# A change to a kernel

A Trainium2 kernel in raw Bass. Each change is traced through the code before it is run; then its result is given, and at the end why.

## The inputs

From the reference program:

~~~python
D_MODEL = 1024
BATCH = 1
SEQ = 1024
DEPTH = 2
DEC_BATCH = 8
DEC_SEQ = 4
PAST_LEN = 8192
PAGE_SIZE = 128
N_META = 16
N_A_LAYERS = (DEPTH + 1) // 2
N_C_LAYERS = DEPTH // 2
EPS = 1e-6
M_HEADS = 4
M_DK = 256
M_DV = 256
M_WIDTH = M_HEADS * M_DV
M_CHUNK = 64
LRU_WIDTH = 1024
LRU_BLOCKS = 8
LRU_BS = LRU_WIDTH // LRU_BLOCKS
CONV_W = 4
LRU_C = 8.0
G_HEADS = 4
G_DK = 256
G_DV = 512
G_KW = G_HEADS * G_DK
G_VW = G_HEADS * G_DV
G_RANK = 16
G_TAU = 16.0
G_CHUNK = 64
EVEN_SPLITS = (M_HEADS * M_DK, M_HEADS * M_DK, M_WIDTH, M_WIDTH, M_HEADS, M_HEADS, M_WIDTH, LRU_WIDTH, LRU_WIDTH)
EVEN_IN = sum(EVEN_SPLITS)
EVEN_OUT = M_WIDTH + LRU_WIDTH
ODD_SPLITS = (G_KW, G_KW, G_VW, G_VW, G_RANK)
ODD_IN = sum(ODD_SPLITS)
kernel_name = 'hybrid_mlstm_rglru_gla_step'
F32 = jnp.float32
~~~

The reference program's inputs, by name, type and shape:

~~~text
x_prompt: float32 [1, 1024, 1024]
x_sample: float32 [8, 4, 1024]
state_mlstm_C: float32 [1, 8, 4, 256, 256]
state_mlstm_n: float32 [1, 8, 4, 256]
state_mlstm_m: float32 [1, 8, 4]
state_rglru_h: float32 [1, 8, 1024]
state_rglru_conv: float32 [1, 8, 3, 1024]
state_gla_S: float32 [1, 8, 4, 256, 512]
meta_tokens: float32 [16, 1024]
pre_norm_a: float32 [1, 1024]
post_norm_a: float32 [1, 1024]
w_in_a: float32 [1, 1024, 7176]
w_out_a: float32 [1, 2048, 1024]
mlstm_b_i: float32 [1, 4]
mlstm_b_f: float32 [1, 4]
mlstm_norm: float32 [1, 1024]
conv_w: float32 [1, 4, 1024]
conv_b: float32 [1, 1024]
lru_w_a: float32 [1, 8, 128, 128]
lru_b_a: float32 [1, 1024]
lru_w_x: float32 [1, 8, 128, 128]
lru_b_x: float32 [1, 1024]
lru_lambda: float32 [1, 1024]
pre_norm_c: float32 [1, 1024]
post_norm_c: float32 [1, 1024]
w_in_c: float32 [1, 1024, 6160]
w_out_c: float32 [1, 2048, 1024]
gla_alpha_up: float32 [1, 16, 1024]
gla_alpha_b: float32 [1, 1024]
gla_norm: float32 [1, 2048]
~~~

## The kernel

This version passes the check below. Parts that the changes do not touch are left out, as marked.

~~~python
from contextlib import ExitStack
import concourse.bass as bass
from concourse import mybir
P = 128
D = 1024
KT = D // P
NP_TOK = 1040
NSEQ, SLEN = 8, 4
T = NP_TOK + NSEQ * SLEN
NC = 9
LAST = T - 8 * P
TAIL = NP_TOK - 8 * P
NS = NSEQ * SLEN
K3 = 3 * NS
LOWK = 80
KH, HC = KT // 2, T // 2
TC = 358
TP = 3 * TC
H = 4
DK = 256
# ... lines 21 to 27 left out
C_V0 = 17
# ... lines 29 to 33 left out
V_MNORM, V_GNORM = 80, 88
V_ALPHAB = 104
V_GATEB = 112
# ... lines 37 to 46 left out
    a.ps = lambda name, shape: ctx.enter_context(nc.psum_tensor(name, shape, F32))
    a.sems = []
    def sem(name):
        a.sems.append(nc.alloc_semaphore(name=name))
        return a.sems[-1]
    a.sem = sem
# ... lines 53 to 57 left out
def linker(eng, sem, base=0):
    k = [0]
    def link(ins):
        k[0] += 1
        ins.then_inc(sem, 1)
        eng.wait_ge(sem, base + k[0])
    link.count = lambda: k[0]
    return link
class Constants:
    def __init__(self, S, a, vecs_d):
        self.S, self.vecs_d = S, vecs_d
        self.made = S.a.sem("const_made")
        self.loaded = S.a.sem("const_loaded")
        self.small = S.a.sem("const_small_made")
        self.chain_a = S.a.sem("vec_act_chain")
        self.chain_d = S.a.sem("vec_dve_chain")
        self.e, self.w, self.z, self.z2, self.p, self.m = (a.sb(f"vec_{n}", [P, 8]) for n in ("e", "w", "z", "z2", "p", "m"))
        self.lam = S.vecs[:, V_LAM:V_LAM + 8]
# ... lines 76 to 78 left out
        S, link = self.S, linker(pool, self.made)
        link(pool.memset(S.ident[:], 0.0))
        link(pool.affine_select(out=S.ident[:], in_=S.ident[:], compare_op=ALU.not_equal, fill=1.0,
                                base=0, pattern=[[-1, P]], channel_multiplier=1))
    def gpsimd_late(self, pool):
        S, link = self.S, linker(pool, self.made, 2)
        link(pool.memset(S.sel[:], 0.0))
        link(pool.affine_select(out=S.sel[:], in_=S.sel[:], compare_op=ALU.not_equal, fill=1.0,
                                base=0, pattern=[[-1, H], [0, P]], channel_multiplier=1))
# ... lines 88 to 96 left out
        link = linker(act, self.chain_a)
# ... lines 98 to 101 left out
        S = self.S
# ... lines 103 to 107 left out
        S, e, z, z2, p, m = self.S, self.e, self.z, self.z2, self.p, self.m
        link = linker(dve, self.chain_d)
# ... lines 110 to 120 left out
        link(dve.scalar_tensor_tensor(out=z[:], in0=p[:], scalar=2.0, in1=m[:], op0=ALU.mult, op1=ALU.add))
        dve.tensor_scalar(S.derived[:, 0, :], z[:], 8.0, None, ALU.mult)
        dve.tensor_scalar(S.derived[:, 1, :], z[:], -8.0, None, ALU.mult)
def stage_norm(nc, S, G, name, x_d, gcol, vecs_d, here):
    with ExitStack() as ctx:
        a = make_alloc(nc, ctx)
        NX = 4
# ... lines 128 to 132 left out
        loaded = [S.a.sem(f"{name}_x_loaded{s}") for s in range(NX)]
        rstd_ready = S.a.sem(f"{name}_rstd_ready")
        act_chain = S.a.sem(f"{name}_act_chain")
# ... lines 136 to 151 left out
        with nc.Block() as block:
            @block.sync
            def _(sp):
                def load(i, u):
                    c = NX * i + u
                    rows = LAST if isinstance(c, int) and c == 8 else P
                    if later(i, 1):
                        sp.wait_ge(xn_ready, c - NX + 1)
                    sp.dma_start(xin[u][0:rows, :], x_d[bass.ds(c * P, rows), :]).then_inc(loaded[u], 16)
# ... lines 161 to 251 left out
            def _(pe):
# ... lines 253 to 273 left out
                pe.wait_ge(lo_ready, NC)
# ... lines 275 to 282 stand in the diff
        self.ps = a.ps(f"{name}_ps", [P, 8, 512])
# ... lines 284 to 286 left out
        self.gemm_done = S.a.sem(f"{name}_gemm_done")
        self.cleared = S.a.sem(f"{name}_pad_cleared")
        self.psum_free = [S.a.sem(f"{name}_psum_free{s}") for s in range(2)]
    def bank(self, s):
        return self.ps[:, 3 * s:3 * s + 3, 0:TC]
# ... lines 292 to 298 stand in the diff
        if not (isinstance(n, int) and n < 2):
            act.wait_ge(self.gemm_done, n - 1)
        act.activation(self.hi[s][:], self.raw[s][:], ACT.Copy).then_inc(self.w_hi_ready, 1)
    def split_lo(self, dve, n, s):
        dve.wait_ge(self.w_hi_ready, n + 1)
        dve.tensor_tensor(self.lo[s][:], self.raw[s][:], self.hi[s][:].bitcast(F32), ALU.subtract
                          ).then_inc(self.w_lo_ready, 1)
    def passes(self, s):
        return (self.hi[s], self.S.XT_hi), (self.hi[s], self.S.XT_lo), (self.lo[s], self.S.XT_hi)
    def products(self, pe, n, s, half, hooks):
# ... lines 309 to 319 left out
    def products_of_tile_0(self, pe, t, half):
        if t == 0:
            pe.wait_ge(self.w_lo_ready, 1)
        if t == 2:
            pe.wait_ge(self.cleared, 2)
        for k in range(KH * half, KH * half + KH):
            for j, (w, x) in enumerate(self.passes(0)):
                ins = pe.matmul(self.ps[:, t, 0:TC], w[:, k, :], x[:, k, t * TC:(t + 1) * TC],
                                start=(k == 0 and j == 0), stop=(k == KT - 1 and j == 2))
        if t == 2 and half == 1:
            ins.then_inc(self.gemm_done, 1)
class HalfProducts:
    def __init__(self, S, G, a, at, name, first, tiles, temps, spilled, before):
        self.tiles = tiles
        self.S, self.G, self.first, self.temps, self.spilled, self.before = S, G, first, temps, spilled, before
        self.sums = a.sb(f"{name}_w_sums", [P, 3, KH, P])
        self.s_hi = a.sb(f"{name}_w_sums_hi", [P, 3, KH, P], F32R)
        self.s_lo = a.sb(f"{name}_w_sums_lo", [P, 3, KH, P], F32R)
        self.t_hi = {i: at.sb(f"{name}_t{i}_hi", [P, KH, HC], F32R) for i in (1, 2, 4)}
        self.t_lo = {i: at.sb(f"{name}_t{i}_lo", [P, KH, HC], F32R) for i in (1, 2, 4)}
        sem = S.a.sem
        self.loaded = [sem(f"{name}_half_w_loaded{s}") for s in range(2)]
        self.chain = sem(f"{name}_w_sums_chain")
        self.summed = sem(f"{name}_w_sums_ready")
        self.upper_hi, self.upper_ready = sem(f"{name}_upper_hi_ready"), sem(f"{name}_upper_ready")
        self.sums_hi, self.sums_ready = sem(f"{name}_sums_hi_ready"), sem(f"{name}_sums_split")
# ... lines 346 to 349 left out
        self.done, self.copied, self.added = sem(f"{name}_product_done"), sem(f"{name}_product_copied"), sem(f"{name}_product_added")
    def tokens(self, i, lo):
        S = self.S
# ... lines 353 to 361 left out
    def load(self, sp, p, s):
        if p:
            sp.wait_ge((self.upper_ready, self.lower_ready)[s], p)
            sp.wait_ge(self.summed, p)
            sp.wait_ge(self.loaded[s], 16 * p)
        else:
# ... lines 368 to 386 stand in the diff
            act.wait_ge(self.done, self.at(p - 1, 2))
        else:
            act.wait_ge(self.G.gemm_done, self.first)
        act.activation(self.G.hi[0][:], self.G.raw[0][:], ACT.Copy).then_inc(self.upper_hi, 1)
# ... lines 391 to 393 left out
    def split_sums_hi(self, act, p):
        act.wait_ge(self.summed, p + 1)
        if p:
            act.wait_ge(self.done, self.at(p - 1, 3))
        act.activation(self.s_hi[:], self.sums[:], ACT.Copy).then_inc(self.sums_hi, 1)
    def split_sums_lo(self, dve, p):
        dve.wait_ge(self.sums_hi, p + 1)
        dve.tensor_tensor(self.s_lo[:], self.sums[:], self.s_hi[:].bitcast(F32), ALU.subtract).then_inc(self.sums_ready, 1)
    def split_lower_hi(self, act, p):
# ... lines 403 to 407 left out
        act.activation(self.G.hi[1][:], self.G.raw[1][:], ACT.Copy).then_inc(self.lower_hi, 1)
    def split_lower_lo(self, dve, p):
        dve.wait_ge(self.lower_hi, p + 1)
        dve.tensor_tensor(self.G.lo[1][:], self.G.raw[1][:], self.G.hi[1][:].bitcast(F32), ALU.subtract).then_inc(self.lower_ready, 1)
    def order(self, p):
        return "1265374" if p else "5412637"
    def at(self, p, product):
        return 7 * p + self.order(p).index(str(product)) + 1
    def out(self, p, product):
        s = (self.at(p, product) + 1) % 4
        return self.G.ps[:, 2 * s:2 * s + 2, 0:HC // 2]
    def wait_read(self, eng, p, product):
        copied = {1: 3 + p} if p else {5: 1, 4: 2, 1: 3}
        added = {6: 1, 2: 2, 5: 3, 3: 4, 7: 6, 4: 7} if p else {6: 1, 2: 4, 3: 5, 7: 7}
        if product in copied:
            eng.wait_ge(self.copied, copied[product])
        else:
            eng.wait_ge(self.added, 7 * p + added[product])
    def product(self, pe, p, product):
        w, t = {1: ("A11", "B11"), 2: ("A12", "B21"), 3: (2, "B22"), 4: ("A22", 4), 5: (0, 1), 6: (1, 2), 7: ("S3", 3)}[product]
        bank = self.out(p, product)
        passes = [(self.weights(w, lo_w), self.tokens(t, lo_t)) for lo_w, lo_t in ((0, 0), (0, 1), (1, 0))]
        for half in range(2):
            cols = slice(half * HC // 2, (half + 1) * HC // 2)
            for k in range(KH):
                for j, (a, b) in enumerate(passes):
# ... lines 434 to 442 stand in the diff
                self.wait_read(pe, (q - 4) // 7, int(self.order((q - 4) // 7)[(q - 4) % 7]))
            if name in "12":
                pe.wait_ge(self.upper_ready, p + 1)
            elif name in "563":
                pe.wait_ge(self.sums_ready, p + 1)
            else:
                pe.wait_ge(self.lower_ready, p + 1)
            if p == 0:
                pe.wait_ge(self.t_used, 2 * KH)
# ... lines 452 to 464 left out
        ta, tb, hi, lo = self.temps[0], self.temps[1], self.S.XT_hi[:].bitcast(F32), self.S.XT_lo[:].bitcast(F32)
# ... lines 466 to 479 left out
        ta, tb = self.temps[0:2]
        return ((1, ta),) if i % 2 == 0 else ((2, tb), (4, ta))
    def t_his(self, act, i):
        k = i // 2
        for m, (u, x) in enumerate(self.t_made(i)):
            act.wait_ge(self.t_sum, 3 * k + i % 2 + m + 1)
            act.activation(self.t_hi[u][:, k, :], x, ACT.Copy).then_inc(self.t_hi_ready, 1)
# ... lines 487 to 507 left out
    def t3_lows(self, dve):
# ... lines 509 to 515 left out
        dve.sem_inc(self.t_ready, 1)
    def copies(self, act, p, upper, lower):
        if p == 0:
            act.wait_ge(self.spilled[1], 32 * self.before)
            self.copy(act, p, 5, lower[1])
# ... lines 521 to 527 stand in the diff
        if p:
            self.split_lower_lo(dve, p)
            dve.wait_ge(self.copied, 3 + p)
            dve.wait_ge(self.spilled[1], 32 * (self.before + p))
            self.add(dve, p, 6, lower[0], upper[0], 0)
            self.add(dve, p, 2, upper[0], upper[0], 1)
# ... lines 534 to 542 stand in the diff
            dve.wait_ge(self.copied, 3)
            self.add(dve, p, 6, upper[1], upper[0], 0)
            into(lower[1], upper[1], 1)
            into(lower[0], upper[1], 1)
# ... lines 547 to 553 stand in the diff
            self.split_sums_lo(dve, p + 1)
        between()
        if p:
            self.add(dve, p, 4, lower[0], lower[0], 6)
    def ready(self, p):
        return 7 * p + 4 if p else 5, 7 * p + 7
# ... lines 560 to 563 left out
def stage_project_a(nc, S, G, lru_w_d, conv0_d, h0_d, scr_d, lru_d, row_d, m0_d, out_conv_p, out_conv_s, out_h_p, out_h_s, out_m, w_out, load_first_head, gain_d):
    with ExitStack() as ctx:
        a = make_alloc(nc, ctx)
        stage = [a.sb(f"pa_stage{s}", [P, 3, TC]) for s in range(2)]
        flat = [s[:].rearrange("p a b -> p (a b)") for s in stage]
# ... lines 569 to 573 left out
        par = a.sb("pa_scalars", [P, 4])
# ... lines 575 to 578 left out
        temps = S.head[:, 0:3 * HC].rearrange("p (k t) -> p k t", t=HC)
# ... lines 580 to 591 left out
        sig = la.sb("pa_sigmoid", [P, 3, TC])
# ... lines 593 to 599 left out
        gates, rows = room[:, 0:TP], room[:, TP:TP + T]
        xf, ab, lf, bb, mm = (room[0:4, TP + (1 + k) * T:TP + (2 + k) * T] for k in range(5))
        sem = S.a.sem
# ... lines 603 to 613 left out
        cleared = sem("pa_cleared")
# ... lines 615 to 619 left out
        lru_spilled = sem("pa_lru_spilled")
# ... lines 621 to 624 left out
        spilled = S.spilled
# ... lines 626 to 631 left out
        final = [sem(f"pa_{x}_tile_ready") for x in ("upper", "lower")]
        z_read = sem("pa_z_sigmoid_read")
        HP = HalfProducts(S, G, a, a, "pa", A_PAIRS0, [A_TILE[kind] + 2 * h for kind in A_KINDS for h in range(H)], tuple(temps[:, k, :] for k in range(3)) + (room[:, 7 * T + 2:7 * T + 2 + HC],), spilled, 4)
# ... lines 635 to 642 left out
        NPAIR = 16
        def kind_of(p):
            return A_KINDS[p // 4], p % 4
        def halves(buf):
            return [buf[:, m * HC:(m + 1) * HC].rearrange("p (a b) -> p a b", b=HC // 2) for m in range(2)]
        upper, lower = halves(flat[0]), halves(flat[1])
# ... lines 649 to 715 left out
        with nc.Block() as block:
# ... lines 717 to 728 left out
                def pair(i, first):
                    if not first:
                        sp.wait_ge(lru_gemm, 3 * i)
                    sp.dma_start(lru_w[:], lru_w_d[bass.ds(i, 1), :, :, :].rearrange("o i m j -> i (o m) j")
                                 ).then_inc(lru_w_in, 16)
                    G.load(sp, 2 * i + 3, 1)
                    G.load(sp, 2 * i + 4, 0)
                    if not first:
                        spill_lru(i - 1)
# ... lines 738 to 740 left out
                def spill(ready, count, s, head, slot_in_head):
                    sp.wait_ge(ready, count)
                    dst = scr_d[0:8, bass.ds(head, 1), :, slot_in_head, :].rearrange("c o p t -> p (o c) t")
                    sp.dma_start(dst, flat[s][:, 0:8 * P].rearrange("p (c t) -> p c t", t=P)).then_inc(spilled[s], 16)
                    sp.dma_start(scr_d[8, bass.ds(head, 1), :, slot_in_head, 0:LAST].rearrange("o p t -> (o p) t"),
                                 flat[s][:, 8 * P:T]).then_inc(spilled[s], 16)
# ... lines 747 to 890 left out
            def _(dve):
# ... lines 892 to 939 left out
                def gate(i):
                    dve.wait_ge(silu_ready, i + 1)
                    if not (isinstance(i, int) and i == 0):
                        dve.wait_ge(lru_out_ready, i)
                    dve.tensor_tensor(silu[:], G.bank(0), sig[:], ALU.mult).then_inc(G.psum_free[0], 1)
                    G.split_lo(dve, 2 * i + 4, 0)
                    dve.wait_ge(logs_ready, i + 1)
                    dve.tensor_tensor(lv[:], lv[:], gr_e[:, 0:T], ALU.subtract).then_inc(root_log, 1)
# ... lines 948 to 960 left out
                for k in range(6):
# ... lines 962 to 964 left out
                    else:
# ... lines 966 to 972 stand in the diff
                HP.split_lower_lo(dve, 0)
                HP.split_upper_lo(dve, 0)
                HP.t3_lows(dve)
                def z_gate(p, m):
                    kind, h = kind_of(p)
# ... lines 978 to 988 left out
            @block.gpsimd
            def _(pool):
# ... lines 991 to 996 stand in the diff
                    def go():
# ... lines 998 to 1009 left out
                def pair(i, hooks):
                    G.products(pe, 2 * i + 1, 1, i, hooks)
                    G.products(pe, 2 * i + 2, 0, i + 1, {})
# ... lines 1013 to 1030 left out
    def __init__(self, S, a, name, w_d, list):
        tiles = len(list)
        self.rows = a.sb(name, [P, tiles, D])
        self.w_d, self.list, self.tiles = w_d, list, tiles
        self.loaded = S.a.sem(f"{name}_in")
    def load(self, sp, pair, done=None):
        sp.dma_start(self.rows[:, bass.ds(2 * pair, 2), :],
                     self.w_d[:, bass.ds(self.list[2 * pair], 2), :]).then_inc(self.loaded if done is None else done, 16)
# ... lines 1039 to 1041 left out
        self.S, self.x_d, self.y_d = S, x_d, y_d
        self.early, self.late, self.order = early, late, order
# ... lines 1044 to 1051 left out
        sem = S.a.sem
# ... lines 1053 to 1134 left out
        self.S, self.x_d, self.y_d = S, x_d, y_d
        self.early, self.late, self.order = early, late, order
# ... lines 1137 to 1144 left out
        sem = S.a.sem
# ... lines 1146 to 1310 left out
        sem = S.a.sem
# ... lines 1312 to 1319 left out
    def load(self, sp):
        sp.dma_start(self.hin, self.scr_d[0, 0, :, 0:8, :]).then_inc(self.hin_in, 16)
        if self.row_d is not None:
            sp.dma_start(self.row, self.row_d[0:1, 0:P].to_broadcast([P, P])).then_inc(self.hin_in, 16)
        sp.dma_start(self.samples, self.scr_d[8, 0, :, 0:8, TAIL:LAST]).then_inc(self.samples_in, 16)
        if self.row_d is not None:
            sp.dma_start(self.z, self.scr_d[0, 0, :, 8:10, :]).then_inc(self.z_in, 16)
def stage_mix_a(nc, S, scr_d, lru_d, row_d, w_early, w_late, post_d, x_d, y_d, c0_d, out_cp, out_cs, first, gain_d):
    with ExitStack() as ctx:
        a = make_alloc(nc, ctx)
        sem = S.a.sem
# ... lines 1331 to 1371 left out
        ps = a.ps("ma_ps", [P, 8, 512])
# ... lines 1373 to 1380 left out
        v_ready = sem("ma_v_ready")
# ... lines 1382 to 1442 left out
        with nc.Block() as block:
# ... lines 1444 to 1903 left out
            def _(pool):
# ... lines 1905 to 1945 left out
                for n in range(NSTEP):
# ... lines 1947 to 1951 left out
                    if n + 1 < H:
# ... lines 1953 to 1960 stand in the diff
        stage = [a.sb(f"pc_stage{s}", [P, 3, TC]) for s in range(2)]
        flat = [s[:].rearrange("p a b -> p (a b)") for s in stage]
        alow = S.alow
        a_up = a.sb("pc_a_up", [LOWK, 8, P], F32R)
        sig = S.head[:, 0:T]
        room = w_out.rows[:].rearrange("p t d -> p (t d)")
        used = [TP]
# ... lines 1968 to 1982 stand in the diff
        a_up_in = sem("pc_a_up_in")
        a_up_hi = sem("pc_a_up_hi_ready")
        a_up_split = sem("pc_a_up_split")
        lg_done = sem("pc_log_gate_done")
        lg_read = sem("pc_log_gate_read")
        act_chain = sem("pc_act_chain")
        soft_ready = sem("pc_softplus_ready")
        par_ready = sem("pc_bias_ready")
        dve_chain = sem("pc_dve_chain")
# ... lines 1992 to 2006 stand in the diff
        def seqs(buf):
# ... lines 2008 to 2010 left out
        with nc.Block() as block:
            @block.sync
            def _(sp):
                def spill(ready, count, s, head, f):
                    sp.wait_ge(ready, count)
                    dst = scr_d[0:8, bass.ds(head, 1), :, f, :].rearrange("c o p t -> p (o c) t")
                    sp.dma_start(dst, flat[s][:, 0:8 * P].rearrange("p (c t) -> p c t", t=P)).then_inc(spilled[s], 16)
                    sp.dma_start(scr_d[8, bass.ds(head, 1), :, f, 0:LAST].rearrange("o p t -> (o p) t"),
                                 flat[s][:, 8 * P:T]).then_inc(spilled[s], 16)
                sp.wait_ge(stack_cleared, 2)
# ... lines 2021 to 2056 stand in the diff
            @block.scalar
            def _(act):
                act.preload_act_table_set('natural_log_exp_and_others')
                act.wait_ge(G.gemm_done, 1)
# ... lines 2061 to 2063 left out
                act.wait_ge(alow_ready, 1)
                act.activation(alow[64:80, :], alow[0:16, :].bitcast(F32), ACT.Copy).then_inc(alow_split, 1)
# ... lines 2066 to 2128 stand in the diff
                dve.wait_ge(alow_split, 2)
                dve.sem_inc(G.psum_free[0], 1)
                dve.wait_ge(a_up_hi, 1)
                dve.tensor_tensor(a_up[64:80, :, :], a_up_raw[64:80, :, :], a_up[64:80, :, :].bitcast(F32), ALU.subtract
                                  ).then_inc(a_up_split, 1)
# ... lines 2134 to 2149 stand in the diff
                    link(dve.tensor_tensor(gt[:, 0:7], gt[:, 0:7], chunked(bsum)[:, 1:8, P // 2 - 1], ALU.add))
                    dve.tensor_copy(gt[:, 8:9], bsum[:, NP_TOK - 1:NP_TOK])
                    dve.tensor_copy(gt[:, 9:17], seqs(bsum)[:, :, SLEN - 1])
                    link(dve.tensor_copy(mid[:], chunked(bsum)[:, :, P // 2 - 1]))
                    assert link.count() == K
# ... lines 2155 to 2201 stand in the diff
                    def go():
                        if t == 0:
# ... lines 2204 to 2206 left out
                            else:
                                pe.wait_ge(lg_read, 3 * i)
                        if t == 2:
                            pe.wait_ge(lg_read, 3 * i + 1)
# ... lines 2211 to 2226 stand in the diff
        sem = S.a.sem
        O = OutRing(S, a, "mc", w_early, w_late, list(range(16)), 1, x_d, y_d)
# ... lines 2229 to 2253 left out
        ps = a.ps("mc_ps", [P, 8, 512])
# ... lines 2255 to 2257 left out
        v_ready = sem("mc_v_hi_ready")
# ... lines 2259 to 2263 left out
        added = sem("mc_state_added")
# ... lines 2265 to 2792 left out
def build_program(nc, io):
    with ExitStack() as ctx:
        S = Names()
        S.a = make_alloc(nc, ctx)
        sb = S.a.sb
        S.vecs = sb("vecs", [P, NVEC])
        S.eps = sb("eps", [P, 1])
        S.tiny = sb("tiny", [P, 1])
        S.ident = sb("ident", [P, P])
        S.mask_one = sb("mask_one", [P, P])
        S.next = sb("next_squares_and_roots", [P, 36])
# ... lines 2804 to 2835 left out
        with ExitStack() as cctx:
# ... lines 2837 to 2847 left out
            with ExitStack() as xctx:
                xa = make_alloc(nc, xctx)
# ... lines 2850 to 2856 stand in the diff
            raw_rows.close()
# ... lines 2858 to 2875 left out
    alow = none.copy()
# ... lines 2877 to 2881 left out
    vecs = [_features(i["pre_norm_a"][0], 8), _features(i["pre_norm_c"][0], 8)]
# ... lines 2883 to 2894 left out
        "w_c": _tiles(i["w_in_c"][0], np.concatenate(ccols)),
# ... lines 2896 to 2920 left out
    pc, pn = c_state(o["c_p"])
# ... lines 2922 to 2938 left out
    io = {k: nc.dram_tensor("in_" + k, v.shape, F32, kind="ExternalInput").ap() for k, v in arrays.items()}
    for k, shape in OUTS.items():
        io[k] = nc.dram_tensor("out_" + k, shape, F32, kind="ExternalOutput").ap()
# ... lines 2942 to 2944 left out
~~~

## The check

Each version is built for the chip and then run in the instruction-level simulator with its race detector on. The run must end, and the outputs must be finite and agree with the reference within bounds. A version can fail by a data race, a semaphore race, a deadlock, NaN or inf, wrong values, a read of memory that it has not written, or a refusal by the build. The simulator fills memory that was never written with NaN and refuses most reads of bytes that still belong to an earlier tile. The race detector takes semaphore waits and drains, with what follows from them, as order. Queue order serves between TensorE's matmuls and transposes, except in the row-tile case below; on another engine it does not order a compute instruction's write after an earlier compute instruction's read, whatever the distance. It also counts as data races, when nothing orders them, two engines on one PSUM bank and 32-partition quadrant, reads included; two matmuls from different row tiles of one tiling mode into one bank and quadrant; and two Pool instructions in which different Q7 cores both read or both write the same 16 partitions, the cores being counted from each operand's start partition. A wait on an engine's compute instruction covers its earlier compute instructions. Most reads of SBUF or PSUM bytes last written under another tensor's name are refused, padding included.

## Change 1, to the kernel above

~~~diff
--- before.py
+++ after.py
@@ -275,8 +275,8 @@
                 G.products_of_tile_0(pe, 2, 0)
                 G.products_of_tile_0(pe, 2, 1)
 class Projection:
-    def __init__(self, S, a, name, w_d):
-        self.S, self.w_d = S, w_d
+    def __init__(self, S, a, name, w_d, skip=0):
+        self.S, self.w_d, self.skip = S, w_d, skip
         self.raw = [a.sb(f"{name}_w_raw{s}", [P, KT, P]) for s in range(2)]
         self.hi = [a.sb(f"{name}_w_hi{s}", [P, KT, P], F32R) for s in range(2)]
         self.lo = [a.sb(f"{name}_w_lo{s}", [P, KT, P], F32R) for s in range(2)]
@@ -292,7 +292,8 @@
     def load(self, sp, n, s):
         if not (isinstance(n, int) and n < 2):
             sp.wait_ge(self.w_lo_ready, n - 1)
-        sp.dma_start(self.raw[s][:], self.w_d[bass.ds(n, 1), :, :, :].rearrange("o p k f -> p (o k) f")
+        tile = n + self.skip if self.skip and n else n
+        sp.dma_start(self.raw[s][:], self.w_d[bass.ds(tile, 1), :, :, :].rearrange("o p k f -> p (o k) f")
                      ).then_inc(self.w_loaded[s], 16)
     def split_hi(self, act, n, s, half):
         act.wait_ge(self.w_loaded[s], 16 * half + 16)
@@ -368,19 +369,19 @@
             sp.wait_ge(self.G.w_lo_ready, self.first - s)
             sp.wait_ge(self.G.w_loaded[s], 16 * ((self.first + 1) // 2 - s))
         sp.dma_start(self.G.raw[s][:], self.G.w_d[self.tiles[p] + s]).then_inc(self.loaded[s], 16)
-    def sum_weights(self, dve, p):
+    def sum_weights(self, pool, p):
         for s in range(2):
-            dve.wait_ge(self.loaded[s], 16 * p + 16)
+            pool.wait_ge(self.loaded[s], 16 * p + 16)
         if p:
-            dve.wait_ge(self.sums_ready, p)
+            pool.wait_ge(self.sums_ready, p)
         up, low = self.G.raw
         s = self.sums
-        dve.tensor_tensor(s[:, 0, :, :], low[:, 0:KH, :], low[:, KH:KT, :], ALU.add).then_inc(self.chain, 1)
-        dve.wait_ge(self.chain, 2 * p + 1)
-        dve.tensor_tensor(s[:, 1, :, :], s[:, 0, :, :], up[:, 0:KH, :], ALU.subtract).then_inc(self.chain, 1)
-        dve.tensor_tensor(low[:, 0:KH, :], up[:, 0:KH, :], low[:, 0:KH, :], ALU.subtract)
-        dve.wait_ge(self.chain, 2 * p + 2)
-        dve.tensor_tensor(s[:, 2, :, :], up[:, KH:KT, :], s[:, 1, :, :], ALU.subtract).then_inc(self.summed, 1)
+        pool.tensor_tensor(s[:, 0, :, :], low[:, 0:KH, :], low[:, KH:KT, :], ALU.add).then_inc(self.chain, 1)
+        pool.wait_ge(self.chain, 2 * p + 1)
+        pool.tensor_tensor(s[:, 1, :, :], s[:, 0, :, :], up[:, 0:KH, :], ALU.subtract).then_inc(self.chain, 1)
+        pool.tensor_tensor(low[:, 0:KH, :], up[:, 0:KH, :], low[:, 0:KH, :], ALU.subtract)
+        pool.wait_ge(self.chain, 2 * p + 2)
+        pool.tensor_tensor(s[:, 2, :, :], up[:, KH:KT, :], s[:, 1, :, :], ALU.subtract).then_inc(self.summed, 1)
     def split_upper_hi(self, act, p):
         act.wait_ge(self.loaded[0], 16 * p + 16)
         if p:
@@ -434,9 +435,11 @@
                     ins = pe.matmul(bank[:, half, :], a[:, k, :], b[:, k, cols], start=(k == 0 and j == 0),
                                     stop=(k == KH - 1 and j == 2))
         ins.then_inc(self.done, 1)
-    def products(self, pe, p):
+    def products(self, pe, p, hook=None):
         for i, name in enumerate(self.order(p)):
             q = 7 * p + i
+            if i == 1 and hook:
+                hook()
             if q == 2:
                 pe.wait_ge(self.G.psum_free[0], (self.first + 1) // 2)
             if q >= 4:
@@ -521,7 +524,7 @@
             self.copy(act, p, 4, lower[0])
         act.wait_ge(self.spilled[0], 32 * (self.before + p))
         self.copy(act, p, 1, upper[0])
-    def sums_of(self, dve, p, upper, lower, more, between):
+    def sums_of(self, dve, p, upper, lower, more, between, middle=lambda: None):
         def into(x, y, after):
             dve.wait_ge(self.added, after)
             dve.tensor_tensor(x, x, y, ALU.add).then_inc(self.added, 1)
@@ -534,9 +537,8 @@
             if more:
                 self.split_upper_lo(dve, p + 1)
             self.add(dve, p, 5, lower[1], lower[0], 1)
+            middle()
             self.add(dve, p, 3, upper[1], lower[1], 3)
-            if more:
-                self.sum_weights(dve, p + 1)
             self.add(dve, p, 7, lower[1], lower[1], 4)
             self.add(dve, p, 7, lower[0], lower[0], 3)
         else:
@@ -547,7 +549,6 @@
             self.add(dve, p, 2, upper[0], upper[0], 1)
             self.split_upper_lo(dve, p + 1)
             self.add(dve, p, 3, upper[1], lower[1], 3)
-            self.sum_weights(dve, p + 1)
             self.add(dve, p, 7, lower[1], lower[1], 5)
             self.add(dve, p, 7, lower[0], lower[0], 3)
         if more:
@@ -966,7 +967,6 @@
                         for i in range(2 * k - 4, 2 * k - 2):
                             HP.t_sums(dve, i)
                             HP.t_lows(dve, i)
-                HP.sum_weights(dve, 0)
                 HP.t3_sum(dve, 0)
                 HP.t3_sum(dve, 1)
                 HP.split_sums_lo(dve, 0)
@@ -991,6 +991,9 @@
                 with pool.Fori(0, 8) as i:
                     pool.wait_ge(gates_ready, 3 * i + 3)
                     pool.tensor_tensor(gi_e[:, 0:T], gi_e[:, 0:T], xc[:, 0:T], ALU.mult).then_inc(ixc_ready, 1)
+                pool.wait_ge(lru_spilled, 32 * 8)
+                for p in range(NPAIR):
+                    HP.sum_weights(pool, p)
             @block.tensor
             def _(pe):
                 def gate_round(i, t):
@@ -1953,8 +1956,10 @@
                         O.split_w_lo_pool(pool, n + 1)
         return O.w_low[:, 0:8, :].bitcast(F32)
 A_POOL_LINKS = 13
-C_TILE = [C_V0 + 16 + 2 * p for p in range(8)] + [C_V0 + 2 * p for p in range(8)]
-C_SPILLED = [32 * (8 + 8 + 2 * h + 2) for h in range(H)]
+C_PLAIN = 6
+GR = 216
+C_TILE = [1 + 2 * p for p in range(8)] + [C_V0 + 16 + 2 * p for p in range(8)] + [C_V0 + C_PLAIN + 2 * p for p in range(5)]
+C_SPILLED = [32 * (3 + pairs) for pairs in (10, 17, 19, 21)]
 def stage_project_c(nc, S, G, a_up_d, scr_d, w_out, load_first_head):
     with ExitStack() as ctx:
         a = make_alloc(nc, ctx)
@@ -1968,15 +1973,13 @@
         def borrow(n):
             used[0] += n
             return room[:, used[0] - n:used[0]]
-        xg, ab, bsum, eqf, ekf = (borrow(n) for n in (TP, TP, T, TP, TP))
-        eq, ek = (e.rearrange("p (a b) -> p a b", b=TC) for e in (eqf, ekf))
+        xg, ab, bsum, eqf, ekf = (borrow(n) for n in (5 * GR, 5 * GR, T, T, T))
         a_up_raw = borrow(8 * P)[0:LOWK, :].rearrange("p (i o) -> p i o", o=P)
         ta, tb, tc, td = (borrow(HC) for _ in range(4))
         gt = a.sb("pc_group_sum", [P, 17])
         par = a.sb("pc_bias", [P, 1])
         mid = a.sb("pc_mid", [P, 8])
         sem = S.a.sem
-        cleared = sem("pc_cleared")
         alow_ready = sem("pc_alow_ready")
         alow_split = sem("pc_alow_split")
         stack_cleared = sem("pc_stack_cleared")
@@ -1992,15 +1995,18 @@
         cent_ready = sem("pc_centred_ready")
         exps_ready = sem("pc_exps_ready")
         qk_ready = sem("pc_qk_ready")
+        v_ready = sem("pc_plain_v_ready")
         sig_ready = sem("pc_sigmoid_ready")
         sig_read = sem("pc_sigmoid_read")
         u_ready = sem("pc_upper_tile_ready")
         l_ready = sem("pc_lower_tile_ready")
         spilled = S.spilled
-        HP = HalfProducts(S, G, a, a, "pc", C_V0, C_TILE, (ta, tb, tc, td), spilled, 8)
-        NPAIR = 16
-        def head_of(p):
-            return p < 8, p % 8 // 2, 2 * (p % 2)
+        HP = HalfProducts(S, G, a, a, "pc", C_PLAIN + 1, C_TILE, (ta, tb, tc, td), spilled, C_PLAIN // 2)
+        NPAIR = 21
+        def kind_of(p):
+            if p < 16:
+                return ("qk", "gated")[p // 8], p % 8 // 2, p % 2
+            return "v", (C_PLAIN + 2 * (p - 16)) // 4, (C_PLAIN + 2 * (p - 16)) % 4
         def halves(buf):
             return [buf[:, m * HC:(m + 1) * HC].rearrange("p (a b) -> p a b", b=HC // 2) for m in range(2)]
         upper, lower = halves(flat[0]), halves(flat[1])
@@ -2021,36 +2027,36 @@
                 for g in (0, 32, 64):
                     sp.dma_start(a_up_raw[g:g + 16, :, :], a_up_d).then_inc(a_up_in, 16)
                 G.load(sp, 2, 0)
-                def pair(i):
-                    n, h, d = 2 * i + 1, i // 2, i % 2
-                    if i < 7:
+                for i in range(C_PLAIN // 2):
+                    n = 2 * i + 1
+                    if n + 2 < C_PLAIN:
                         G.load(sp, n + 2, 1)
                         G.load(sp, n + 3, 0)
                     else:
                         HP.load(sp, 0, 1)
                         HP.load(sp, 0, 0)
-                    if i:
-                        spill(qk_ready, 2 * i, 0, (i - 1) // 2, 2 + (i - 1) % 2)
-                    spill(qk_ready, 2 * i + 1, 1, h, d)
-                for i in range(8):
-                    pair(i)
-                spill(qk_ready, 16, 0, 3, 3)
+                    for m in (n, n + 1):
+                        spill(v_ready, m, m % 2, (m - 1) // 4, 4 + (m - 1) % 4)
                 for p in range(NPAIR):
-                    gated, h, d = head_of(p)
+                    kind, h, d = kind_of(p)
                     if p + 1 < NPAIR:
                         for s in range(2):
                             HP.load(sp, p + 1, s)
-                    if 1 <= p <= w_out.tiles // 2:
+                    if 9 <= p < 9 + w_out.tiles // 2:
+                        sp.wait_ge(qk_ready, 16)
                         sp.wait_ge(HP.t_ready, 1)
-                        w_out.load(sp, p - 1)
+                        w_out.load(sp, p - 9)
                     if p == NPAIR - 2:
                         sp.wait_ge(sig_read, 16)
                         for s in range(2):
                             sp.wait_ge(spilled[s], C_SPILLED[0])
                         load_first_head(sp)
-                    if gated:
-                        spill(u_ready, p + 1, 0, h, 8 + d)
-                        spill(l_ready, p + 1, 1, h, 9 + d)
+                    if kind == "qk":
+                        spill(qk_ready, 2 * p + 1, 0, h, d)
+                        spill(qk_ready, 2 * p + 2, 1, h, 2 + d)
+                    elif kind == "gated":
+                        spill(u_ready, p - 7, 0, h, 8 + 2 * d)
+                        spill(l_ready, p - 7, 1, h, 9 + 2 * d)
                     else:
                         spill(HP.added, HP.ready(p)[0], 0, h, 4 + d)
                         spill(HP.added, HP.ready(p)[1], 1, h, 5 + d)
@@ -2066,63 +2072,91 @@
                 act.wait_ge(a_up_in, 48)
                 act.activation(a_up[:], a_up_raw[:], ACT.Copy).then_inc(a_up_hi, 1)
                 G.split_hi(act, 2, 0, 1)
-                def pair(i):
-                    n, first = 2 * i + 1, i == 0
-                    link = linker(act, act_chain, i)
+                def soft(i):
                     act.wait_ge(par_ready, i + 1)
-                    for t in range(3):
-                        act.wait_ge(lg_done, 3 * i + t + 1)
-                        act.activation(ab[:, t * TC:(t + 1) * TC], G.ps[:, 6 + t % 2, 0:TC], ACT.Abs, bias=par[:])
-                        act.activation(xg[:, t * TC:(t + 1) * TC], G.ps[:, 6 + t % 2, 0:TC], ACT.Identity, bias=par[:]
-                                       ).then_inc(lg_read, 1)
-                    act.wait_ge(lg_read, 3 * i + 3)
-                    link(act.activation(ab, ab, ACT.Exp, scale=-1.0))
-                    act.activation(ab, ab, ACT.Ln, bias=1.0).then_inc(soft_ready, 1)
-                    HP.t_his(act, i)
-                    if i < 7:
-                        G.split_hi(act, n + 2, 1, i + 1)
+                    act.wait_ge(cent_ready, i)
+                    if i < 2:
+                        for t in range(3):
+                            act.wait_ge(lg_done, 3 * i + t + 1)
+                            act.activation(ab[:, t * TC:(t + 1) * TC], G.ps[:, 6 + t % 2, 0:TC], ACT.Abs, bias=par[:])
+                            act.activation(xg[:, t * TC:(t + 1) * TC], G.ps[:, 6 + t % 2, 0:TC], ACT.Identity, bias=par[:]
+                                           ).then_inc(lg_read, 1)
                     else:
-                        HP.split_sums_hi(act, 0)
+                        act.wait_ge(lg_done, i + 5)
+                        rows = G.ps[:, 0:5, HC // 2:HC // 2 + GR]
+                        act.activation(ab.rearrange("p (a b) -> p a b", b=GR), rows, ACT.Abs, bias=par[:])
+                        act.activation(xg.rearrange("p (a b) -> p a b", b=GR), rows, ACT.Identity, bias=par[:]).then_inc(lg_read, 1)
+                    act.wait_ge(lg_read, 3 * i + 3 if i < 2 else i + 5)
+                    act.activation(ab[:, 0:T], ab[:, 0:T], ACT.Exp, scale=-1.0).then_inc(act_chain, 1)
+                    act.wait_ge(act_chain, i + 1)
+                    act.activation(ab[:, 0:T], ab[:, 0:T], ACT.Ln, bias=1.0).then_inc(soft_ready, 1)
+                def exps(i):
                     act.wait_ge(cent_ready, i + 1)
-                    if not first:
+                    if i:
                         act.wait_ge(qk_ready, 2 * i)
-                    act.activation(eqf[:, 0:T], bsum, ACT.Exp, scale=1.0 / 16)
+                    act.activation(eqf, bsum, ACT.Exp, scale=1.0 / 16)
                     act.activation(S.gf[:, i, :], gt[:], ACT.Exp, scale=1.0 / 16)
-                    act.activation(ekf[:, 0:T], bsum, ACT.Exp, scale=-1.0 / 16).then_inc(exps_ready, 1)
-                    if i < 7:
-                        G.split_hi(act, n + 3, 0, i + 2)
-                for i in range(8):
-                    pair(i)
+                    act.activation(ekf, bsum, ACT.Exp, scale=-1.0 / 16).then_inc(exps_ready, 1)
+                def v_tile(n):
+                    s = n % 2
+                    act.wait_ge(G.gemm_done, n + 1)
+                    if n >= 3:
+                        act.wait_ge(spilled[s], 32 * ((n - 1) // 2))
+                    act.activation(stage[s][:], G.bank(s), ACT.Copy).then_inc(v_ready, 1)
+                    act.wait_ge(v_ready, n)
+                    act.sem_inc(G.psum_free[s], 1)
+                    if n + 2 <= C_PLAIN:
+                        G.split_hi(act, n + 2, s, (n + 2) // 2)
+                HP.t_his(act, 0)
+                HP.t_his(act, 1)
+                soft(0)
+                v_tile(1)
+                exps(0)
+                HP.t_his(act, 2)
+                HP.t_his(act, 3)
+                v_tile(2)
+                soft(1)
+                HP.t_his(act, 4)
+                v_tile(3)
+                HP.t_his(act, 5)
+                HP.t_his(act, 6)
+                v_tile(4)
+                HP.t_his(act, 7)
+                HP.split_sums_hi(act, 0)
+                v_tile(5)
                 HP.split_lower_hi(act, 0)
                 HP.split_upper_hi(act, 0)
+                v_tile(6)
                 HP.t3_his(act)
-                act.preload_act_table_set('sigmoid_and_others')
                 def sigmoid(p, m, x):
                     act.wait_ge(HP.added, HP.ready(p)[m])
-                    act.wait_ge(sig_read, 2 * p + m)
+                    act.wait_ge(sig_read, 2 * (p - 8) + m)
                     act.activation(sig, x[:, 0:T], ACT.Sigmoid).then_inc(sig_ready, 1)
                 for p in range(NPAIR):
-                    gated, h, d = head_of(p)
+                    kind, h, d = kind_of(p)
                     if p == 8:
+                        act.preload_act_table_set('sigmoid_and_others')
+                    if p == 16:
                         act.preload_act_table_set('natural_log_exp_and_others')
+                    if 1 <= p < 8:
+                        exps(p)
                     HP.copies(act, p, upper, lower)
                     if p + 1 < NPAIR:
                         HP.split_upper_hi(act, p + 1)
+                    if 1 <= p < 7:
+                        soft(p + 1)
                     if p + 1 < NPAIR:
                         HP.split_sums_hi(act, p + 1)
-                    if gated:
+                    if kind == "gated":
                         sigmoid(p, 0, flat[0])
                     if p + 1 < NPAIR:
                         HP.split_lower_hi(act, p + 1)
-                    if gated:
+                    if kind == "gated":
                         sigmoid(p, 1, flat[1])
             @block.vector
             def _(dve):
                 dve.memset(a_up_raw, 0.0).then_inc(stack_cleared, 1)
                 dve.memset(alow[:].bitcast(F32), 0.0).then_inc(stack_cleared, 1)
-                dve.memset(eqf[:, T:TP], 0.0).then_inc(cleared, 1)
-                dve.memset(ekf[:, T:TP], 0.0).then_inc(cleared, 1)
-                dve.wait_ge(cleared, 2)
                 dve.wait_ge(alow_ready, 1)
                 dve.tensor_tensor(alow[32:48, :].rearrange("p (a b) -> p a b", b=TC), G.ps[0:16, 0:3, 0:TC],
                                   alow[0:16, :].bitcast(F32).rearrange("p (a b) -> p a b", b=TC), ALU.subtract).then_inc(alow_split, 1)
@@ -2134,16 +2168,12 @@
                 G.split_lo(dve, 2, 0)
                 dve.tensor_copy(par[:], S.vecs[:, V_ALPHAB:V_ALPHAB + 1]).then_inc(par_ready, 1)
                 K = 5
-                def pair(i):
-                    n, first = 2 * i + 1, i == 0
+                def chain(i):
                     link = linker(dve, dve_chain, K * i)
-                    HP.t_sums(dve, i)
-                    if i == 7:
-                        HP.sum_weights(dve, 0)
                     dve.wait_ge(soft_ready, i + 1)
                     link(dve.scalar_tensor_tensor(out=xg[:, 0:T], in0=xg[:, 0:T], scalar=0.0, in1=ab[:, 0:T],
                                                   op0=ALU.min, op1=ALU.subtract))
-                    if not first:
+                    if i:
                         dve.wait_ge(exps_ready, i)
                     link(dve.tensor_tensor_scan(bsum, S.reset[:], xg[:, 0:T], 0.0, ALU.mult, ALU.add))
                     link(dve.tensor_tensor(gt[:, 0:8], chunked(bsum)[:, :, P - 1], chunked(bsum)[:, :, P // 2 - 1], ALU.subtract))
@@ -2155,47 +2185,61 @@
                     dve.tensor_tensor(chunked(bsum), chunked(bsum), mid[:].unsqueeze(2).to_broadcast([P, 8, P]), ALU.subtract
                                       ).then_inc(cent_ready, 1)
                     dve.tensor_copy(par[:], S.vecs[:, V_ALPHAB + 1 + i:V_ALPHAB + 2 + i]).then_inc(par_ready, 1)
-                    if i < 7:
-                        G.split_lo(dve, n + 2, 1)
-                    else:
-                        HP.split_sums_lo(dve, 0)
-                    dve.wait_ge(exps_ready, i + 1)
-                    dve.wait_ge(G.gemm_done, n + 1)
-                    if not first:
-                        dve.wait_ge(spilled[1], 32 * i)
-                    dve.scalar_tensor_tensor(out=stage[1][:], in0=G.bank(1), scalar=DK ** -0.5, in1=eq,
-                                             op0=ALU.mult, op1=ALU.mult).then_inc(qk_ready, 1)
-                    dve.wait_ge(qk_ready, 2 * i + 1)
-                    dve.sem_inc(G.psum_free[1], 1)
+                def token_sums(i):
+                    HP.t_sums(dve, i)
                     HP.t_lows(dve, i)
-                    if i == 7:
-                        HP.split_lower_lo(dve, 0)
-                        HP.t3_sum(dve, 0)
-                        HP.t3_sum(dve, 1)
-                    dve.wait_ge(G.gemm_done, n + 2)
-                    if not first:
-                        dve.wait_ge(spilled[0], 32 * i)
-                    dve.tensor_tensor(stage[0][:], G.bank(0), ek, ALU.mult).then_inc(qk_ready, 1)
-                    dve.wait_ge(qk_ready, 2 * i + 2)
-                    dve.sem_inc(G.psum_free[0], 1)
-                    if i < 7:
-                        G.split_lo(dve, n + 3, 0)
-                for i in range(8):
-                    pair(i)
+                token_sums(0)
+                token_sums(1)
+                chain(0)
+                G.split_lo(dve, 3, 1)
+                token_sums(2)
+                token_sums(3)
+                G.split_lo(dve, 4, 0)
+                token_sums(4)
+                chain(1)
+                G.split_lo(dve, 5, 1)
+                token_sums(5)
+                token_sums(6)
+                G.split_lo(dve, 6, 0)
+                token_sums(7)
+                HP.t3_sum(dve, 0)
+                HP.t3_sum(dve, 1)
+                HP.split_sums_lo(dve, 0)
+                HP.split_lower_lo(dve, 0)
                 HP.split_upper_lo(dve, 0)
                 HP.t3_lows(dve)
-                def gate(p, m, x):
-                    gated, h, d = head_of(p)
-                    dve.wait_ge(sig_ready, 2 * p + m + 1)
-                    e = V_GNORM + 4 * h + d + m
-                    dve.scalar_tensor_tensor(out=x[:, 0:T], in0=x[:, 0:T], scalar=S.vecs[:, e:e + 1], in1=sig,
+                def decay(p, m):
+                    dve.wait_ge(exps_ready, p + 1)
+                    dve.wait_ge(HP.added, HP.ready(p)[m])
+                    x = flat[m][:, 0:T]
+                    if m == 0:
+                        ins = dve.scalar_tensor_tensor(out=x, in0=x, scalar=DK ** -0.5, in1=eqf, op0=ALU.mult, op1=ALU.mult)
+                    else:
+                        ins = dve.tensor_tensor(x, x, ekf, ALU.mult)
+                    ins.then_inc(qk_ready, 1)
+                def gate(p, m):
+                    q, h, d = p - 8, kind_of(p)[1], kind_of(p)[2]
+                    dve.wait_ge(sig_ready, 2 * q + m + 1)
+                    e = V_GNORM + 4 * h + 2 * d + m
+                    x = flat[m][:, 0:T]
+                    dve.scalar_tensor_tensor(out=x, in0=x, scalar=S.vecs[:, e:e + 1], in1=sig,
                                              op0=ALU.mult, op1=ALU.mult).then_inc((u_ready, l_ready)[m], 1)
-                    dve.wait_ge((u_ready, l_ready)[m], p + 1)
+                    dve.wait_ge((u_ready, l_ready)[m], q + 1)
                     dve.sem_inc(sig_read, 1)
+                def finish(p, m):
+                    if kind_of(p)[0] == "qk":
+                        decay(p, m)
+                    elif kind_of(p)[0] == "gated":
+                        gate(p, m)
                 for p in range(NPAIR):
-                    if p and head_of(p - 1)[0]:
-                        gate(p - 1, 1, flat[1])
-                    HP.sums_of(dve, p, upper, lower, p + 1 < NPAIR, (lambda: gate(p, 0, flat[0])) if head_of(p)[0] else (lambda: None))
+                    if p:
+                        finish(p - 1, 1)
+                    HP.sums_of(dve, p, upper, lower, p + 1 < NPAIR, lambda: finish(p, 0),
+                               (lambda: chain(p + 1)) if 1 <= p < 7 else (lambda: None))
+            @block.gpsimd
+            def _(pool):
+                for p in range(NPAIR):
+                    HP.sum_weights(pool, p)
             @block.tensor
             def _(pe):
                 def gate_round(i, t):
@@ -2211,16 +2255,22 @@
                         pe.matmul(G.ps[:, 6 + t % 2, 0:TC], a_up[:, i, :], alow[:, t * TC:(t + 1) * TC], start=True, stop=True
                                   ).then_inc(lg_done, 1)
                     return go
-                def pair(i):
-                    k = 4 if i == 0 else 1
-                    G.products(pe, 2 * i + 1, 1, i, {k + t: gate_round(i, t) for t in range(3)})
-                    G.products(pe, 2 * i + 2, 0, i + 1, {})
-                for i in range(8):
-                    pair(i)
-                pe.wait_ge(G.psum_free[1], 8)
-                pe.wait_ge(lg_read, 24)
+                def gate_rounds(i):
+                    def go():
+                        pe.wait_ge(lg_read, i + 4)
+                        for t in range(5):
+                            n = min(GR, TP - t * GR)
+                            ins = pe.matmul(G.ps[:, t, HC // 2:HC // 2 + n], a_up[:, i, :], alow[:, t * GR:t * GR + n],
+                                            start=True, stop=True)
+                        ins.then_inc(lg_done, 1)
+                    return go
+                for n in range(1, C_PLAIN + 1):
+                    rounds = {1: {4 + t: gate_round(0, t) for t in range(3)}, 3: {1 + t: gate_round(1, t) for t in range(3)}}
+                    G.products(pe, n, n % 2, n // 2, rounds.get(n, {}))
+                pe.wait_ge(G.psum_free[1], C_PLAIN // 2)
+                pe.wait_ge(lg_read, 6)
                 for p in range(NPAIR):
-                    HP.products(pe, p)
+                    HP.products(pe, p, gate_rounds(p + 1) if 1 <= p < 7 else None)
 def stage_mix_c(nc, S, scr_d, w_early, w_late, post_d, x_d, y_d, s0_d, out_sp, out_ss, first):
     with ExitStack() as ctx:
         a = make_alloc(nc, ctx)
@@ -2850,7 +2900,7 @@
                 S.reset = w_early.rows[:].rearrange("p t d -> p (t d)")[:, 0:T]
                 S.XT_hi = xa.sb("c_XT_hi", [P, KT, TP], F32R)
                 S.XT_lo = xa.sb("c_XT_lo", [P, KT, TP], F32R)
-                G = Projection(S, xa, "pc", io["w_c"])
+                G = Projection(S, xa, "pc", io["w_c"], C_V0 - 1)
                 stage_norm(nc, S, G, "nc", scr_y, V_PRE_C, None, done_rows)
                 stage_project_c(nc, S, G, io["a_up"], scr_c, w_early, first.load)
             w_late = OutWeights(S, make_alloc(nc, raw_rows), "wout_c_late", io["w_oc"], list(range(10, 16)))
~~~

### Trace

1. The diff in order.
- `Projection` gains `skip`; `load` reads tile n+skip when n is nonzero.
- `sum_weights` moves from the vector queue to Pool (SBUF `sums`, `G.raw`; semaphores `chain`, `summed`, `loaded`, `sums_ready`).
- `products` gains a `hook`, called at i == 1.
- `sums_of` gains `middle` and drops its `sum_weights` calls.
- Stage A: the vector call is removed; Pool waits `lru_spilled` 256 and loops 16 pairs.
- Stage C constants: `C_PLAIN` 6, `GR` 216, new `C_TILE` and `C_SPILLED`.
- Scratch: `xg`, `ab` become 5*216 = 1080 columns, `eqf`, `ekf` become T; `cleared` goes, `v_ready` comes; `HP` starts at tile 7 with 21 pairs.
- SP: new spill and load order.
- ACT: `soft`, `exps`, `v_tile`. DVE: `chain`, `decay`, `gate`, `finish`. Pool: a new block.
- PE: `gate_rounds` writes banks 0 to 4, columns from HC//2, semaphores `lg_read`, `lg_done`.
- `build_program` passes skip C_V0 - 1 = 16.

2. Tiles. `C_V0` = 17. Plain tiles n = 1..6 load 17..22. `C_TILE` has 8+8+5 = 21 entries: 1..15, 33..47, then 23, 25, 27, 29, 31, each with its neighbour. Tiles 1..48 are each taken once. `kind_of(16)` gives head 6//4 = 1, slot 2, which is v tile 6, matching weight tile 23. Closed.

3. Pool weights. All operands are SBUF, so the rule that GpSimd cannot touch PSUM is kept. The first operation writes sums 0 and is followed by `pool.wait_ge(self.chain, 2 * p + 1)`. The second reads it. The third overwrites `low[:, 0:KH]`, whose earlier read was the first operation, already waited. The fourth waits `chain` 2p+2 for sums 1. For p > 0, `sums_ready` p orders the overwrite of sums 0 to 2 after the split. SP's `wait_ge(self.summed, p)` is on the fourth operation and covers the third. Closed.

4. Startup of stage C: does ACT meet DVE in a cycle? ACT: `t_his` 0, 1, `soft(0)`, `v_tile(1)` (which ends in `split_hi(3)`), `exps(0)`. DVE: `token_sums` 0, 1, `chain(0)`, `split_lo(3)`. `chain(0)` waits `soft_ready` 1, and `soft(0)` waits `lg_done` 1..3 from PE tile 1's hooks. PE tile 3 then has its weights and runs the rounds for `soft(1)`. ACT reaches `soft(1)` after `v_tile(2)`, whose gemm (count 3) needs only tile 2. DVE `split_lo(4)` needs `v_tile(2)`, which ACT reaches after `t_his` 3. `split_lo(5)` follows `v_tile(3)`; `split_lo(6)` follows `v_tile(4)`. `HP.load(0, 0)` waits `w_lo_ready` 7, which tiles 0..6 provide. No cycle shows.

5. Middle trip p = 1. DVE `finish(0, 1)` raises `qk_ready` to 2; ACT `exps(1)` waits 2 and `cent_ready` 2, set by `chain(1)`. ACT then does its copies, upper split and `soft(2)`. DVE's `middle` runs `chain(2)`, which waits `soft_ready` 3 and `exps_ready` 2, both coming without DVE's later work. No cycle.

6. PSUM geometry. T = 1072, HC = 536, HC//2 = 268. A gate round occupies columns 268..484 of banks 0..4; each matmul stays in one bank. Product outputs use columns 0..268 of bank pair 2s, 2s+1 with s = (at+1)%4. The columns are disjoint. Are partial sums harmed by `start=True` clearing the bank's bits? The hook falls between two whole products on PE, so no group is open. Closed for accumulation.

7. Is the round ordered against readers in the same banks? Disjoint columns are not enough: the Trainium skill's page on PSUM says two engines on one bank and quadrant collide whatever the columns, and the check counts this. For p = 1, the order is "1265374". Product 1 has `at` = 8, s = 9%4 = 1, so banks 2 and 3. It ends with `ins.then_inc(self.done, 1)`, making done 8. At i = 1, before any wait of that trip, `hook()` runs `gate_rounds(2)`. Its only wait is `pe.wait_ge(lg_read, i + 4)`, that is 6, already required by `pe.wait_ge(lg_read, 6)` ahead of the pair loop. The t = 2 and t = 3 matmuls then write banks 2 and 3.

8. The reader of banks 2 and 3 is ACT: `self.copy(act, p, 1, upper[0])` in `copies(1)`. The body of `copy` is left out, but it must read product 1 and so comes after it; PE's later `wait_read` for product 1 is on `copied` 4, the count this copy raises. That wait is made at q - 4 = 7, so q = 11, long after the hook. Nothing at the hook waits `copied` 4. Conversely, the copy is not made to wait for `lg_done`: `soft(2)`, which does wait 7, comes after `copies(1)` on ACT. Hence PE writes of banks 2 and 3 and the ACT read of the same banks have no order.

9. A second pair. Product 7 of p = 0 has `at` 7, s = 0, banks 0 and 1, read by DVE's two `add(dve, p, 7, ...)` calls. The waits PE has passed by the hook at q = 8 are `wait_read` for q = 7 (position 3, product 2) and `upper_ready` 2, whose split stands before the adds of 3 and 7. `wait_read` for product 7 comes only at q = 10. So the t = 0 and t = 1 matmuls can meet those reads too. Product 6 in banks 4, 5 is waited only after the hook, at `wait_read` for q = 8; its last add precedes or follows `split_upper_lo` on partly omitted lines, so it is not relied on.

10. The reader side: `soft(2)` reads banks 0..4 on ACT after `lg_done` 7, while PE moves on to product 7 of pair 1 (q = 12, s = 2, banks 4, 5). Its waits are `wait_read` of product 2 and `lower_ready` 2, neither of them `lg_read` 7. Bank 4, between that write and this read, is thus another unordered pair.

11. Read extent: the last round has n = min(216, 1074 - 864) = 210, so `rows` reads columns 478..484 of bank 4 without a gate matmul having written them. Whether stage norm wrote them under this PSUM name stands on omitted lines. The values land in `ab` and `xg` columns 1074..1080, past T. This read occurs in `soft(2)`, after the copy of step 8.

12. Ranking. The missing order between the `gate_rounds(2)` matmuls and the copy of product 1 holds on every schedule and is met first, at pair 1 of stage C. The DVE reads of product 7 and the bank 4 overlap follow, then the possible unwritten columns. The forecast is a PSUM bank conflict reported as a data race.

Verdict before the run: it fails with a data race (chance of passing: 5 in 100).

### Result

The version failed with a data race.

~~~text
PsumBankConflict: PSUM bank conflict (core 0): PE WRITE(pc_ps) and the earlier DVE READ(pc_ps) both use PSUM bank 0, partitions 0-31, and nothing orders them: the earlier instruction is DVE instruction #1344 and engine PE is only synchronized with DVE instructions through #1341.
Prior Instruction I-13435 : DVE TensorTensor wait:S[pc_product_added]>=3 out=[dt.float32@pc_stage1_set:[[1074, 128], [1, 536]]] in=[dt.float32@pc_ps_set:[[4096, 128], [512, 2], [1, 268]], dt.float32@pc_stage1_set:[[1074, 128], [1, 536]]] op=AluOpType.add  update:S[pc_product_added]++1
Current Instruction I-15064 :  PE Matmult wait:S[pc_log_gate_read]>=6 out=[dt.float32@pc_ps_set+268:[[4096, 128], [1, 216]]] in=[dt.float32r@pc_alow_set:[[1074, 80], [1, 216]], dt.float32r@pc_a_up_set+256:[[1024, 80], [1, 128]]] start_tensor_calc=True stop_tensor_calc=True tile_size=(128, 128) tile_position=(0, 0) 
~~~

## Trying a fix

Step 9: PE I-15064 is `gate_rounds(2)`'s t = 0 write; DVE #1344 is the second product 7 add. `upper_ready` orders DVE's instructions only through #1341. The patch waits for every older reader, drains `rows` before PE resumes (step 10), and defines step 11's six columns.

~~~diff
--- before.py
+++ after.py
@@ -2142,8 +2142,8 @@
                         exps(p)
                     HP.copies(act, p, upper, lower)
+                    if 1 <= p < 7:
+                        soft(p + 1)
                     if p + 1 < NPAIR:
                         HP.split_upper_hi(act, p + 1)
-                    if 1 <= p < 7:
-                        soft(p + 1)
                     if p + 1 < NPAIR:
                         HP.split_sums_hi(act, p + 1)
@@ -2258,5 +2258,7 @@
                 def gate_rounds(i):
                     def go():
-                        pe.wait_ge(lg_read, i + 4)
+                        pe.wait_ge(HP.added, 7 * (i - 1))
+                        pe.wait_ge(HP.copied, i + 2)
+                        pe.matmul(G.ps[:, 4, HC // 2:HC // 2 + GR], a_up[:, i, :], alow[:, 0:GR], start=True, stop=True)
                         for t in range(5):
                             n = min(GR, TP - t * GR)
@@ -2264,4 +2266,5 @@
                                             start=True, stop=True)
                         ins.then_inc(lg_done, 1)
+                        pe.wait_ge(lg_read, i + 5)
                     return go
                 for n in range(1, C_PLAIN + 1):
~~~

At the hook, `added` 7p and `copied` 3+p cover every outstanding product read; `lg_read` then holds PE until `soft` has read the banks. A deadlock is the new risk: `split_upper_hi` likely waits for product 2, so `soft` now precedes it, and its other waits need only earlier work. A hidden later fault in trips 1 to 20 remains possible. Chance of passing: 80 in 100.

The patched version passed the check.

The run confirms the added order, with no deadlock; the patched version was not run on a chip. It cures the fault and keeps the change, but no run tested a hunk alone, and the bank 4 matmul guards against left-out lines. The printed wait on `at(p - 1, 2)` makes `split_upper_hi` need product 2, so `soft` has to stand before it. The wait on `added` also orders PE after some reads that the rounds cannot meet, such as that of product 4 of pair 1 in banks 6 and 7.

## Why change 1 failed

The rule, from the check text and the Trainium skill's page on PSUM, goes by bank and quadrant, so disjoint columns do not help. Before the change, gate rounds wrote banks 6 and 7, apart from the plain products' banks, and `pe.wait_ge(lg_read, 24)` ended them before the pairs. A chip would be harmed if the accesses overlap: that page gives a hardware error, even at disjoint columns, and says that colliding readers mostly get wrong data.

The trace in hindsight. The forecast was right. Steps 7 and 9 decided it; step 9 names the reported pair.

Step 12 is false where it says the copy of product 1 "is met first". The t = 0 matmul into bank 0 precedes t = 2 into bank 2 on PE, and the message names DVE's read of product 7.

Step 9 is false where it puts the place of product 6's add in pair 0 on partly omitted lines: the printed branch of `sums_of` has its one add before `split_upper_lo`, so `upper_ready` 2 covers that read at the hook.

Step 8 follows from the printed waits, and so does the bank 4 overlap of step 10 with product 7, but the first run stopped before either could be reported. Step 8 infers the read from the omitted body of `copy`, and step 11 leaves its unwritten columns to omitted lines. Neither is settled by the results, since the patched version both adds the order and writes those columns.

To carry over. When matmuls are put into spare columns of PSUM banks that a ring of products uses, check, per bank and quadrant, that the waits PE has passed before the new matmul, with what follows from them, cover each earlier access by another engine; free columns give no safety. Then check the new matmuls' own readers against the next writes and reads there.
